# A change to a kernel

A Trainium2 kernel in Tile. Each change is traced through the code before it is run; then its result is given, and at the end why.

## The inputs

From the reference program:

~~~python
D_MODEL = 2048
BATCH = 1
SEQ = 256
DEPTH = 1
CHUNK = 64
Q_BLOCK = 128
N_MEM = 256
HG_HEADS = 16
HG_KDIM = 128
HG_VDIM = D_MODEL // HG_HEADS
HG_K = HG_HEADS * HG_KDIM
HG_V = HG_HEADS * HG_VDIM
MLA_HEADS = 16
Q_LORA = 512
KV_LORA = 512
QK_NOPE = 128
QK_ROPE = 64
V_HEAD = 128
MLA_QK = QK_NOPE + QK_ROPE
MLA_V = MLA_HEADS * V_HEAD
ROPE_THETA = 10000.0
XA_HEADS = 4
XA_HEAD_DIM = 128
XA_WIDTH = XA_HEADS * XA_HEAD_DIM
D_FF = 5632
FFN_RESIDUAL_WEIGHT = 0.5
EPS = 1e-6
IN_SPLITS = (HG_K, HG_K, HG_V, HG_V, Q_LORA, KV_LORA, QK_ROPE, D_MODEL, D_MODEL)
IN_DIM = HG_K + HG_K + HG_V + HG_V + Q_LORA + KV_LORA + QK_ROPE + D_MODEL + D_MODEL
kernel_name = 'hybrid_hgrn2_mla_macaron_sandwich_memory_block'
~~~

The reference program's inputs, by name, type and shape:

~~~text
x: float32 [1, 256, 2048]
mem: float32 [1, 256, 2048]
positions: int32 [1, 256]
hgrn_lb_logits: float32 [2, 2048]
ffn1_pre_g: float32 [1, 2048]
ffn1_w_gate: float32 [1, 2048, 5632]
ffn1_w_up: float32 [1, 2048, 5632]
ffn1_w_down: float32 [1, 5632, 2048]
ffn1_post_g: float32 [1, 2048]
mix_pre_g: float32 [1, 2048]
w_in: float32 [1, 2048, 13376]
hg_norm_g: float32 [1, 2048]
mla_q_norm_g: float32 [1, 512]
mla_w_q_up: float32 [1, 512, 3072]
mla_kv_norm_g: float32 [1, 512]
mla_w_kv_up: float32 [1, 512, 4096]
w_branch_a: float32 [1, 2048, 2048]
w_branch_b: float32 [1, 2048, 2048]
w_out: float32 [1, 2048, 2048]
mix_post_g: float32 [1, 2048]
xa_pre_g: float32 [1, 2048]
xa_mem_g: float32 [1, 2048]
xa_w_q: float32 [1, 2048, 512]
xa_w_k: float32 [1, 2048, 512]
xa_w_v: float32 [1, 2048, 512]
xa_w_o: float32 [1, 512, 2048]
xa_post_g: float32 [1, 2048]
ffn2_pre_g: float32 [1, 2048]
ffn2_w_gate: float32 [1, 2048, 5632]
ffn2_w_up: float32 [1, 2048, 5632]
ffn2_w_down: float32 [1, 5632, 2048]
ffn2_post_g: float32 [1, 2048]
~~~

## The kernel

This version passes the check below.

~~~python
import math
from contextlib import ExitStack
import concourse.bass as bass
import concourse.tile as tile
from concourse import mybir
from concourse._compat import with_exitstack
from concourse.masks import make_identity
F32 = mybir.dt.float32
F32R = mybir.dt.float32r
BF16 = mybir.dt.bfloat16
I32 = mybir.dt.int32
U8 = mybir.dt.uint8
AF = mybir.ActivationFunctionType
ALU = mybir.AluOpType
AX = mybir.AxisListType
P = 128
D = 2048
T = 256
KC = D // P
DFF = 5632
EPS = 1e-6
NBLK = DFF // 256
SEG = ((0, 12), (12, 22))
NEG = -1.0e30
SKEW = 2
HOLD = 1
TAIL = 5
WARM = 12
GCOL = {"ffn1": 0, "mix": 16, "xa": 32, "mem": 48, "ffn2": 64, "qn": 80, "kvn": 84, "hg": 88, "lb0": 104, "lb1": 120}
NGC = 136
GROW = {"ffn1": 0, "mix": 1, "xa": 2, "ffn2": 3}
class Layer:
    def __init__(self, ctx, tc, A):
        self.tc, self.nc, self.A = tc, tc.nc, A
        nc = self.nc
        ep = lambda name, bufs, **k: ctx.enter_context(tc.tile_pool(name=name, bufs=bufs, **k))
        self.cst = ep("cst", 1)
        self.small = ep("small", 4)
        self.wraw = ep("wraw", 4)
        self.wsp = ep("wsp", 3)
        self.xp = ep("xp", 4)
        self.hp = ep("hp", 4)
        self.sl = ep("sl", 1)
        self.t2 = ep("t2", 4)
        self.jk = ep("jk", 1)
        self.gb = ep("gb", 2)
        self.pg = ep("pg", 4, space=bass.MemoryType.PSUM)
        self.pm = ep("pm", 4, space=bass.MemoryType.PSUM)
        self.n = 0
        self.plan, self.at, self.ready = [], 0, 0
        self.spare = {}
        self.last_mm = None
        self.q = []
        self.pending = []
        self.later = []
        self.ident = self.cst.tile([P, P], F32, name="ident")
        make_identity(nc, self.ident)
        self.gc = self.cst.tile([P, NGC], F32, name="gc")
        nc.gpsimd.dma_start(out=self.gc, in_=A["gcol"])
    def nm(self, s):
        self.n += 1
        return f"{s}_{self.n}"
    SLOTS = {"A": 8, "B": 6, "G": 4, "C": 5}
    def slot(self, tag, s="s", dt=F32):
        return self.sl.tile([P, 1024], dt, name=self.nm(s), tag=tag, bufs=self.SLOTS[tag])
    def tmp(self, s="t", dt=F32):
        return self.t2.tile([P, 512], dt, name=self.nm(s), tag="t")
    def tmu(self, s):
        return self.t2.tile([P, 512], F32, name=self.nm(s), tag="u", bufs=3)
    def sm(self, n, s="m"):
        return self.small.tile([P, n], F32, name=self.nm(s), tag=f"sm{n}", bufs=8)
    def bank(self, s="pm"):
        return self.pm.tile([P, 512], F32, name=self.nm(s), tag="m")
    def feed(self, ahead):
        nc = self.nc
        while self.ready < min(self.at + ahead, len(self.plan)):
            src = self.plan[self.ready]
            spare = self.ready in self.spare
            n = src.shape[-1]
            raw = self.wraw.tile([P, n], F32, name=self.nm("raw"), tag="raw")
            nc.sync.dma_start(out=raw, in_=src)
            if spare:
                hi, lo = self.slot(self.spare[self.ready], "whi", F32R), self.slot(self.spare[self.ready], "wlo", F32R)
            else:
                hi = self.wsp.tile([P, n], F32R, name=self.nm("whi"), tag="whi")
                lo = self.wsp.tile([P, n], F32R, name=self.nm("wlo"), tag="wlo")
            self.last_hi = nc.scalar.activation(hi, raw, AF.Copy)
            nc.vector.tensor_tensor(lo, raw, hi.bitcast(F32), ALU.subtract)
            self.q.append((hi, lo))
            self.ready += 1
    def weights(self, behind=False):
        with self.tc.high_priority(), self.tc.issue_after(self.last_lo.ins) if behind else ExitStack():
            self.feed(1)
        self.at += 1
        return self.q.pop(0)
    def gemm(self, act, k0, k1, name="g", head=0, tail=0, warm=0):
        nc = self.nc
        ps = [self.pg.tile([P, 512], F32, name=self.nm(name), tag="g") for _ in range(2)]
        if warm:
            self.keep_warm(ps[1], warm)
        n = (k1 - k0) // 2
        groups = ([range(head)] if head else []) + [range(i, i + 1) for i in range(head, n - tail)] + ([range(n - tail, n)] if tail else [])
        for grp in groups:
            if grp[0] >= head and (grp[0] - head) % 2 == 0:
                self.settle(1)
            w = [self.weights(self.pending and grp[0] > head) for _ in grp]
            if self.later and self.later[0][0] <= self.at:
                with self.tc.issue_after(self.last_hi.ins):
                    self.later.pop(0)[1]()
            ks = [k0 + 2 * t + c for t in grp for c in range(2)]
            order = [(k, m) for k in ks for m in range(2)] if len(ks) == 2 else [(k, m) for m in range(2) for k in ks]
            for k, m in order:
                wh, wl = w[(k - ks[0]) // 2]
                c = slice(512 * ((k - k0) % 2), 512 * ((k - k0) % 2) + 512)
                ah, al = act(k, m)
                nc.tensor.matmul(ps[m], lhsT=ah, rhs=wh[:, c], start=(k == k0), stop=False)
                nc.tensor.matmul(ps[m], lhsT=ah, rhs=wl[:, c], start=False, stop=False)
                self.last_mm = nc.tensor.matmul(ps[m], lhsT=al, rhs=wh[:, c], start=False, stop=(k == k1 - 1))
        self.settle()
        return ps
    def keep_warm(self, ps, n):
        with self.tc.issue_after(self.last_mm.ins) if self.last_mm else ExitStack():
            for _ in range(n):
                self.nc.tensor.matmul(ps[:, :P], lhsT=self.ident, rhs=self.ident, start=True, stop=True)
    def rstd(self, ss, n, width):
        v = self.nc.vector
        a, y, t = self.sm(n, "ra"), self.sm(n, "ry"), self.sm(n, "rt")
        v.tensor_scalar(a, ss, 1.0 / width, EPS, ALU.mult, ALU.add)
        v.tensor_scalar(y.bitcast(I32), a.bitcast(I32), -0.5, 1597463007.0, ALU.mult, ALU.add)
        v.tensor_scalar(a, a, -0.5, None, ALU.mult)
        for i in range(3):
            if n == 1:
                v.scalar_tensor_tensor(t, y, a, y, ALU.mult, ALU.mult)
            else:
                v.tensor_tensor(t, y, y, ALU.mult)
                v.tensor_tensor(t, t, a, ALU.mult)
            v.scalar_tensor_tensor(y, t, 1.5, y, ALU.add, ALU.mult)
        return y
    def rstd_tile(self, ss, m, width):
        s = self.sm(1, "s1")
        self.nc.vector.tensor_reduce(s, ss[:, 4 * m : 4 * m + 4], axis=AX.X, op=ALU.add)
        return self.rstd(s, 1, width)
    def part_split(self, hi, lo, ps, scale=None):
        nc = self.nc
        if scale is not None:
            nc.scalar.activation(hi, ps, AF.Copy, scale=scale)
            nc.vector.scalar_tensor_tensor(lo, ps, scale, hi.bitcast(F32), ALU.mult, ALU.subtract)
        else:
            nc.scalar.activation(hi, ps, AF.Copy)
            nc.vector.tensor_tensor(lo, ps, hi.bitcast(F32), ALU.subtract)
    def gain_split(self, hi, lo, pieces):
        nc = self.nc
        for o, ps, g in pieces:
            ins = nc.scalar.activation(hi[:, o], ps, AF.Identity, scale=self.gc[:, g : g + 1])
        for o, ps, g in pieces:
            self.last_lo = nc.vector.scalar_tensor_tensor(lo[:, o], ps, self.gc[:, g : g + 1], hi[:, o].bitcast(F32), ALU.mult, ALU.subtract)
        return ins
    def turn(self, h, hi, lo):
        nc = self.nc
        b, o = self.tmp("hb"), self.tmp("hT")
        nc.vector.transpose(b, h)
        bv = b.rearrange("p (m c q t) -> p m c q t", m=2, c=2, q=4)
        ov = o.rearrange("p (c m x t) -> p m c x t", c=2, m=2, x=4)
        def strips(x):
            for q in range(4):
                nc.scalar.activation(ov[32 * q : 32 * q + 32, :, :, x, :], bv[32 * x : 32 * x + 32, :, :, q, :], AF.Copy)
        self.defer([lambda x=x: strips(x) for x in range(4)] + [lambda: self.part_split(hi, lo, o)])
    def defer(self, jobs):
        self.later += [(self.at + 3, f) for f in jobs]
    def turn_heads(self, ps, r, name, swap):
        nc = self.nc
        o = self.slot("A", name)
        ov = o.rearrange("p (c m x t) -> p m c x t", c=4, m=2, x=4)
        def strips(b, m, half):
            bv = b.rearrange("p (c q t) -> p c q t", c=4, q=4)
            for x in (2 * half, 2 * half + 1):
                for q in range(4):
                    to, src = ov[32 * q : 32 * q + 32, m, :, x, :], bv[32 * x : 32 * x + 32, :, q, :]
                    if (x + q) % 2 == 0:
                        nc.scalar.activation(to, src, AF.Copy)
                    else:
                        nc.vector.tensor_copy(to, src)
        for m in range(2):
            a, b = self.tmu("ta"), self.tmu("tb")
            nc.scalar.activation(a, ps[m], AF.Identity, scale=r[m])
            nc.vector.transpose(b, a)
            self.defer([lambda b=b, m=(1 - m if swap else m), x=x: strips(b, m, x) for x in range(2)])
        return o
    def block_T(self, hi, lo, x, gcols=None, scale=None):
        for half in range(2):
            ps = self.bank("pT")
            for c in range(2):
                for m in range(2):
                    self.nc.tensor.transpose(
                        ps[:, c * 256 + m * P : c * 256 + m * P + P],
                        x[:, m * 512 + (2 * half + c) * P : m * 512 + (2 * half + c + 1) * P],
                        self.ident,
                    )
            if gcols is None:
                s = slice(512 * half, 512 * half + 512)
                self.part_split(hi[:, s], lo[:, s], ps, scale=scale)
            else:
                k = 2 * half
                ins = self.gain_split(hi, lo, [(slice(256 * (k + c), 256 * (k + c) + 256), ps[:, 256 * c : 256 * c + 256], gcols + k + c) for c in range(2)])
        return ins if gcols is not None else None
    def sumsq(self, ss_col, src, scale=1.0):
        junk = self.jk.tile([P, 512], BF16, name=self.nm("sq"), tag="jk")
        self.nc.scalar.activation(junk[:, : src.shape[-1]], src, AF.Square, scale=scale, accum_out=ss_col)
    def step(self, xs, which, ys=None, post=None):
        nc = self.nc
        hi = [self.hp.tile([P, 1024], F32R, name=self.nm("hh"), tag="hh") for _ in range(4)]
        lo = [self.hp.tile([P, 1024], F32R, name=self.nm("hl"), tag="hl") for _ in range(4)]
        ss = self.sm(8, "ss")
        def add(j, m, a, b):
            if ys is not None:
                v = slice(m * 512 + a, m * 512 + b)
                nc.vector.scalar_tensor_tensor(xs[j][:, v], ys[j][:, v], post[m][0], xs[j][:, v], ALU.mult, ALU.add)
        g0 = GCOL[which]
        for m in range(2):
            for half in range(2):
                add(0, m, 256 * half, 256 * half + 256)
                ps = self.bank("pT")
                for c in range(2):
                    a = m * 512 + (2 * half + c) * P
                    nc.tensor.transpose(ps[:, c * P : c * P + P], xs[0][:, a : a + P], self.ident)
                self.gain_split(hi[0], lo[0], [(slice((2 * half + c) * 256 + m * P, (2 * half + c) * 256 + m * P + P), ps[:, c * P : c * P + P], g0 + 2 * half + c) for c in range(2)])
        first, r, after, los = self.last_lo, [], [], {}
        def block(j):
            with self.tc.issue_after((los[1] if j == 3 else first).ins):
                for m in range(2):
                    if j == 3 and post is not None:
                        post[m][1]()
                    add(j, m, 0, 512)
                last = self.block_T(hi[j], lo[j], xs[j], gcols=g0 + 4 * j)
                los[j] = self.last_lo
                if j == HOLD:
                    after.append(last)
        def factors():
            with self.tc.issue_after(after[0].ins):
                for j in range(4):
                    for m in range(2):
                        self.sumsq(ss[:, m * 4 + j : m * 4 + j + 1], xs[j][:, m * 512 : m * 512 + 512])
            r.extend(self.rstd_tile(ss, m, D) for m in range(2))
        self.pending = [lambda j=j: block(j) for j in range(1, 4)] + [factors]
        return hi, lo, r
    def settle(self, n=4):
        for f in self.pending[:n]:
            f()
        self.pending = self.pending[n:]
    def load_gain(self, which, j):
        g = self.gb.tile([P, 512], F32, name=self.nm("gb"), tag="gb")
        self.nc.gpsimd.dma_start(out=g, in_=self.A["grow"][GROW[which] : GROW[which] + 1, 512 * j : 512 * j + 512].to_broadcast([P, 512]))
        return g
    def postnorm_block(self, j, m, g, y, src, ss, weight):
        self.sumsq(ss[:, m * 4 + j : m * 4 + j + 1], src)
        gain = lambda: self.nc.vector.scalar_tensor_tensor(y, src, weight, g, ALU.mult, ALU.mult)
        if j < 3:
            return gain()
        return self.rstd_tile(ss, m, D), gain
    def ffn(self, st, which, aside=None):
        nc = self.nc
        act, r = self.halves(st[0], st[1]), st[2]
        ys = [None] * 4
        ss, ry = self.sm(8, "ssy"), []
        for si, (b0, b1) in enumerate(SEG):
            quads = []
            for b in range(b0, b1):
                ps = self.gemm(act, 0, KC, "gu", head=SKEW if b == 0 else 0, warm=WARM if b == 0 else 0)
                if (b - b0) % 2 == 0:
                    tag = "A" if len(quads) < 4 else "B"
                    hi, lo = self.slot(tag, "fh", F32R), self.slot(tag, "fl", F32R)
                    quads.append((hi, lo))
                if b == 0 and aside:
                    with self.tc.issue_after(self.last_lo.ins):
                        aside()
                h = self.tmp("h")
                for m in range(2):
                    sg = self.tmu("sg")
                    nc.scalar.activation(sg[:, :256], ps[m][:, :256], AF.Silu, scale=r[m])
                    nc.vector.scalar_tensor_tensor(h[:, m * 256 : m * 256 + 256], ps[m][:, 256:], r[m], sg[:, :256], ALU.mult, ALU.mult)
                s = slice(512 * ((b - b0) % 2), 512 * ((b - b0) % 2) + 512)
                self.turn(h, hi[:, s], lo[:, s])
            fa = self.halves([q[0] for q in quads], [q[1] for q in quads])
            for j in range(4):
                ps = self.gemm(fa, 0, 2 * (b1 - b0), "dn", tail=TAIL if si == 1 and j == 3 else 0)
                if si == 0:
                    ys[j] = self.slot("G", "y")
                    for m in range(2):
                        nc.scalar.activation(ys[j][:, m * 512 : m * 512 + 512], ps[m], AF.Copy)
                else:
                    g = self.load_gain(which, j)
                    for m in range(2):
                        yv = ys[j][:, m * 512 : m * 512 + 512]
                        nc.vector.tensor_tensor(yv, ps[m], yv, ALU.add)
                        ry.append(self.postnorm_block(j, m, g, yv, yv, ss, 0.5))
        return ys, ry[-2:]
    def plan_ffn(self, which):
        gu, dn = self.A[which + "_gu"], self.A[which + "_dn"]
        for b0, b1 in SEG:
            self.plan += [gu[b, t] for b in range(b0, b1) for t in range(KC // 2)]
            self.plan += [dn[j, t] for j in range(4) for t in range(b0, b1)]
        n = len(self.plan)
        self.spare.update({n - 1 - i: "C" if i < 2 else "B" for i in range(4)})
    def load_x(self):
        xs = []
        for j in range(4):
            x = self.xp.tile([P, 1024], F32, name=self.nm("x"), tag="x")
            for m in range(2):
                with self.tc.high_priority():
                    self.nc.sync.dma_start(out=x[:, m * 512 : m * 512 + 512], in_=self.A["x"][m * P : m * P + P, 512 * j : 512 * j + 512])
            xs.append(x)
            with self.tc.high_priority():
                self.feed(2 * j + 2)
        return xs
    def finish(self, xs, ys, post, out):
        for m in range(2):
            for j in range(4):
                if j == 3:
                    post[m][1]()
                s = slice(m * 512, m * 512 + 512)
                self.nc.vector.scalar_tensor_tensor(ys[j][:, s], ys[j][:, s], post[m][0], xs[j][:, s], ALU.mult, ALU.add)
                eng = self.nc.sync if j % 2 == 0 else self.nc.scalar
                eng.dma_start(out=out[m * P : m * P + P, 512 * j : 512 * j + 512], in_=ys[j][:, s])
    def gemm_T(self, act, nk, name="gt"):
        nc = self.nc
        ps = [self.pg.tile([P, 512], F32, name=self.nm(name), tag="g") for _ in range(2)]
        for k in range(nk):
            if k % 2 == 0:
                wh, wl = self.weights()
            ah, al = act(k)
            for f in range(4):
                c = slice(512 * (k % 2) + f * P, 512 * (k % 2) + f * P + P)
                o = ps[f // 2][:, (f % 2) * 256 : (f % 2) * 256 + 256]
                first, last = k == 0 and f % 2 == 0, k == nk - 1 and f % 2 == 1
                nc.tensor.matmul(o, lhsT=wh[:, c], rhs=ah, start=first, stop=False)
                nc.tensor.matmul(o, lhsT=wh[:, c], rhs=al, start=False, stop=False)
                nc.tensor.matmul(o, lhsT=wl[:, c], rhs=ah, start=False, stop=last)
        return ps
    @staticmethod
    def whole(hi, lo):
        return lambda k: (hi[k // 4][:, (k % 4) * 256 : (k % 4) * 256 + 256], lo[k // 4][:, (k % 4) * 256 : (k % 4) * 256 + 256])
    @staticmethod
    def halves(hi, lo):
        return lambda k, m: (
            hi[k // 4][:, (k % 4) * 256 + m * P : (k % 4) * 256 + m * P + P],
            lo[k // 4][:, (k % 4) * 256 + m * P : (k % 4) * 256 + m * P + P],
        )
    def mixer_consts(self):
        nc, v, c = self.nc, self.nc.vector, self.cst
        self.lmask = c.tile([P, 12 * 64], U8, name="lmask")
        for i in range(2):
            lm = self.tmp("lm")
            nc.gpsimd.dma_start(out=lm[:, : 6 * 64], in_=self.A["lmask"][:, 384 * i : 384 * i + 384])
            v.tensor_copy(self.lmask[:, 384 * i : 384 * i + 384], lm[:, : 6 * 64])
        self.cut = c.tile([P, 256], F32, name="cut")
        nc.gpsimd.memset(self.cut, 1.0)
        for i in range(4):
            nc.gpsimd.memset(self.cut[:, 64 * i : 64 * i + 1], 0.0)
        self.amask = c.tile([P, 384], F32, name="amask")
        nc.gpsimd.memset(self.amask, 0.0)
        nc.gpsimd.memset(self.amask[0:64, 64:128], NEG)
        nc.gpsimd.memset(self.amask[0:64, 320:384], NEG)
        x0 = self.gc[:, GCOL["lb0"] : GCOL["lb0"] + 16]
        x1 = self.gc[:, GCOL["lb1"] : GCOL["lb1"] + 16]
        self.la, self.lc = c.tile([P, 16], F32, name="la"), c.tile([P, 16], F32, name="lc")
        m, e0, e1 = (c.tile([P, 16], F32, name=n) for n in ("lbm", "lbe0", "lbe1"))
        v.tensor_tensor(m, x0, x1, ALU.max)
        v.tensor_tensor(self.la, x0, m, ALU.subtract)
        v.tensor_tensor(self.lc, x1, m, ALU.subtract)
        nc.scalar.activation(e0, self.la, AF.Exp)
        nc.scalar.activation(e1, self.lc, AF.Exp)
        v.tensor_tensor(e0, e0, e1, ALU.add)
        nc.scalar.activation(e1, e0, AF.Ln)
        v.tensor_tensor(self.la, self.la, e1, ALU.subtract)
        v.tensor_tensor(self.lc, self.lc, e1, ALU.subtract)
        self.lca = c.tile([P, 16], F32, name="lca")
        v.tensor_tensor(self.lca, self.lc, self.la, ALU.subtract)
        pi = c.tile([P, 2], I32, name="posi")
        nc.gpsimd.dma_start(out=pi, in_=self.A["pos"])
        pf = c.tile([P, 2], F32, name="posf")
        v.tensor_copy(pf, pi)
        fr = c.tile([P, 32], F32, name="freq")
        nc.gpsimd.dma_start(out=fr, in_=self.A["invf"].to_broadcast([P, 32]))
        wk = self.tmp("ang")
        ang, n, tail, w = (wk[:, 64 * i : 64 * i + 64] for i in range(4))
        for m_ in range(2):
            v.tensor_scalar(ang[:, 32 * m_ : 32 * m_ + 32], fr, pf[:, m_ : m_ + 1], None, ALU.mult)
        magic = 12582912.0
        def parts(x, bits, count):
            out = []
            for _ in range(count):
                e = math.floor(math.log2(abs(x)))
                q = 2.0 ** (e - bits + 1)
                pz = math.floor(x / q) * q
                out.append(pz)
                x -= pz
            return out
        big = 2 * math.pi * 4096
        v.tensor_scalar(n, ang, 1.0 / big, magic, ALU.mult, ALU.add)
        v.tensor_scalar(n, n, -magic, None, ALU.add)
        bp = parts(big, 7, 5)
        for p_ in bp[:3]:
            v.scalar_tensor_tensor(ang, n, -p_, ang, ALU.mult, ALU.add)
        v.tensor_scalar(tail, n, -bp[3], None, ALU.mult)
        v.scalar_tensor_tensor(tail, n, -bp[4], tail, ALU.mult, ALU.add)
        v.tensor_scalar(n, ang, 1.0 / (2 * math.pi), magic, ALU.mult, ALU.add)
        v.tensor_scalar(n, n, -magic, None, ALU.add)
        sp = parts(2 * math.pi, 11, 4)
        for p_ in sp[:2]:
            v.scalar_tensor_tensor(ang, n, -p_, ang, ALU.mult, ALU.add)
        v.tensor_tensor(ang, ang, tail, ALU.add)
        for p_ in sp[2:]:
            v.scalar_tensor_tensor(ang, n, -p_, ang, ALU.mult, ALU.add)
        lim = 3.1415925
        self.sin2, self.cos2 = c.tile([P, 2, 64], F32, name="sin2"), c.tile([P, 2, 64], F32, name="cos2")
        for k, dst in ((0, self.sin2), (1, self.cos2)):
            if k == 1:
                v.tensor_scalar(ang, ang, math.pi / 2, None, ALU.add)
            v.tensor_scalar(w, ang, math.pi, None, ALU.is_gt)
            v.scalar_tensor_tensor(ang, w, -2 * math.pi, ang, ALU.mult, ALU.add)
            v.tensor_scalar(w, ang, -math.pi, None, ALU.is_lt)
            v.scalar_tensor_tensor(ang, w, 2 * math.pi, ang, ALU.mult, ALU.add)
            v.tensor_scalar(w, ang, lim, -lim, ALU.min, ALU.max)
            for h in range(2):
                nc.scalar.activation(dst[:, :, 32 * h : 32 * h + 32], w.rearrange("p (m f) -> p m f", m=2), AF.Sin)
    def rotary(self, out, src, m, nh):
        v = self.nc.vector
        a, b = self.tmp("ra"), self.tmp("rb")
        av, bv = (t[:, : nh * 64].rearrange("p (h d) -> p h d", d=64) for t in (a, b))
        cb = self.cos2[:, m : m + 1, :].to_broadcast([P, nh, 64])
        sb = self.sin2[:, m : m + 1, :].to_broadcast([P, nh, 64])
        v.tensor_tensor(av, src, cb, ALU.mult)
        v.tensor_tensor(bv, src, sb, ALU.mult)
        v.tensor_tensor(out[:, :, 0:32], av[:, :, 0:32], bv[:, :, 32:64], ALU.subtract)
        v.tensor_tensor(out[:, :, 32:64], av[:, :, 32:64], bv[:, :, 0:32], ALU.add)
    def latent(self, ps, r, gkey):
        nc = self.nc
        c, ss = self.slot("C", "c"), self.sm(2, "ss")
        for m in range(2):
            nc.scalar.activation(c[:, m * 512 : m * 512 + 512], ps[m], AF.Identity, scale=r[m])
            self.sumsq(ss[:, m : m + 1], ps[m], scale=r[m])
        r2 = self.rstd(ss, 2, 512)
        for m in range(2):
            nc.vector.tensor_scalar(c[:, m * 512 : m * 512 + 512], c[:, m * 512 : m * 512 + 512], r2[:, m : m + 1], None, ALU.mult)
        hi, lo = self.slot("B", "ch", F32R), self.slot("B", "cl", F32R)
        self.block_T(hi, lo, c, gcols=GCOL[gkey])
        return [hi], [lo]
    def key_pe(self, act, r):
        nc = self.nc
        ps = self.bank("kpe")
        wh, wl = self.weights()
        for k in range(KC):
            ah, al = act(k)
            c = slice(64 * k, 64 * k + 64)
            nc.tensor.matmul(ps[:64, :256], lhsT=wh[:, c], rhs=ah, start=(k == 0), stop=False)
            nc.tensor.matmul(ps[:64, :256], lhsT=wh[:, c], rhs=al, start=False, stop=False)
            nc.tensor.matmul(ps[:64, :256], lhsT=wl[:, c], rhs=ah, start=False, stop=(k == KC - 1))
        kt = self.tmp("kt")
        nc.vector.tensor_copy(kt[:64, :256], ps[:64, :256])
        pk = self.bank("pk")
        for m in range(2):
            nc.tensor.transpose(pk[:, m * 64 : m * 64 + 64], kt[:64, m * P : m * P + P], self.ident[:64, :64])
        kr = self.tmp("kr")
        k2 = self.tmp("k2")
        for m in range(2):
            nc.scalar.activation(kr[:, m * 64 : m * 64 + 64], pk[:, m * 64 : m * 64 + 64], AF.Identity, scale=r[m])
            for h in range(2):
                o = k2[:, m * P + h * 64 : m * P + h * 64 + 64].rearrange("p (h d) -> p h d", h=1)
                self.rotary(o, kr[:, m * 64 : m * 64 + 64].rearrange("p (h d) -> p h d", h=1), m, 1)
        pt = self.bank("pT")
        for m in range(2):
            nc.tensor.transpose(pt[:, m * P : m * P + P], k2[:, m * P : m * P + P], self.ident)
        self.kpeT = self.cst.tile([P, 512], F32, name="kpeT")
        nc.gpsimd.memset(self.kpeT, 0.0)
        for h in range(2):
            nc.vector.tensor_copy(self.kpeT[64 * h : 64 * h + 64, 256 * h : 256 * h + 256], pt[64 * h : 64 * h + 64, :256])
    def query_pe(self, ps):
        nc = self.nc
        out = self.slot("B", "qpeT")
        rot = [self.tmp("qr") for _ in range(2)]
        for m in range(2):
            self.rotary(rot[m].rearrange("p (h d) -> p h d", d=64), ps[m].rearrange("p (h d) -> p h d", d=64), m, 8)
        for half in range(2):
            pt = self.bank("pT")
            for c in range(2):
                for m in range(2):
                    nc.tensor.transpose(pt[:, c * 256 + m * P : c * 256 + m * P + P], rot[m][:, (2 * half + c) * P : (2 * half + c + 1) * P], self.ident)
            nc.scalar.activation(out[:, 512 * half : 512 * half + 512], pt, AF.Copy)
        return out
    def copies(self, ps, engine, tag="C"):
        out = self.slot(tag, "cp")
        for i in range(2):
            if engine == 0:
                self.nc.scalar.activation(out[:, 512 * i : 512 * i + 512], ps[i], AF.Copy)
            else:
                self.nc.vector.tensor_copy(out[:, 512 * i : 512 * i + 512], ps[i])
        return out
    def attend(self, g, qn, kn, qpe, value):
        nc = self.nc
        scale = 192.0 ** -0.5
        probs = []
        for h in range(4):
            c = 256 * h
            kc = 256 * (h % 2)
            pc = 256 * ((4 * g + h) // 2 % 4)
            ps = self.bank("sc")
            for m, n0 in ((0, 0), (1, P)):
                w = P + P * m
                o = ps[:, n0 : n0 + w]
                nc.tensor.matmul(o, lhsT=qn[:, c + m * P : c + m * P + P], rhs=kn[:, c : c + w], start=True, stop=False)
                nc.tensor.matmul(o, lhsT=qpe[:, pc + m * P : pc + m * P + P], rhs=self.kpeT[:, kc : kc + w], start=False, stop=True)
            s = self.tmp("s")
            nc.vector.scalar_tensor_tensor(s[:, :384], ps[:, :384], scale, self.amask, ALU.mult, ALU.add)
            mx, sums = self.sm(2, "mx"), self.sm(2, "su")
            for m, n0 in ((0, 0), (1, P)):
                nc.vector.tensor_reduce(mx[:, m : m + 1], s[:, n0 : n0 + P + P * m], axis=AX.X, op=ALU.max)
            nc.vector.tensor_scalar(mx, mx, -1.0, None, ALU.mult)
            for m, n0 in ((0, 0), (1, P)):
                sv = s[:, n0 : n0 + P + P * m]
                nc.scalar.activation(sv, sv, AF.Exp, bias=mx[:, m : m + 1], accum_out=sums[:, m : m + 1])
            nc.vector.reciprocal(sums, sums)
            for m, n0 in ((0, 0), (1, P)):
                sv = s[:, n0 : n0 + P + P * m]
                nc.vector.tensor_scalar(sv, sv, sums[:, m : m + 1], None, ALU.mult)
            probs.append(s)
        v = value()
        pts = []
        for h in range(4):
            pts.append(self.tmp("pT"))
            pt = self.bank("pT")
            for i in range(3):
                nc.tensor.transpose(pt[:, i * P : i * P + P], probs[h][:, i * P : i * P + P], self.ident)
            nc.scalar.activation(pts[h][:, :384], pt[:, :384], AF.Copy)
        hi, lo = self.slot("A", "obh", F32R), self.slot("A", "obl", F32R)
        for hp in range(2):
            po = self.bank("po")
            for hh in range(2):
                h = 2 * hp + hh
                o = po[:, hh * 256 : hh * 256 + 256]
                nc.tensor.matmul(o, lhsT=v[:, h * P : h * P + P], rhs=pts[h][:, 0:256], start=True, stop=False)
                nc.tensor.matmul(o[:, P:], lhsT=v[:, 512 + h * P : 512 + h * P + P], rhs=pts[h][:, 256:384], start=False, stop=True)
            self.part_split(hi[:, 512 * hp : 512 * hp + 512], lo[:, 512 * hp : 512 * hp + 512], po)
        return hi, lo
    def hgrn_units(self, g, act, r):
        nc = self.nc
        q = self.turn_heads(self.gemm(act, 0, KC, "hq"), r, "q", True)
        ps = self.gemm(act, 0, KC, "og")
        og = self.slot("A", "og")
        for m in range(2):
            nc.scalar.activation(og[:, m * 512 : m * 512 + 512], ps[m], AF.Identity, scale=r[m])
        f = self.turn_heads(self.gemm(act, 0, KC, "hf"), r, "f", False)
        ps = self.gemm(act, 0, KC, "hv")
        v = self.slot("A", "v")
        for m in range(2):
            nc.scalar.activation(v[:, m * 512 : m * 512 + 512], ps[m], AF.Identity, scale=r[m])
        nc.scalar.activation(q, q, AF.Silu)
        nc.scalar.activation(og, og, AF.Silu)
        return q, f, v, og
    def hgrn(self, g, q, f, v, og):
        nc, V, S = self.nc, self.nc.vector, self.nc.scalar
        h4 = lambda t: t.rearrange("p (h t) -> p h t", h=4)
        heads = [(slice(256 * h, 256 * h + 256), slice(4 * g + h, 4 * g + h + 1)) for h in range(4)]
        t1, t2 = self.slot("C", "t1"), self.slot("C", "t2")
        S.activation(t1, f, AF.Abs)
        pre = self.tc.keep_in_program_order(S.preload_act_table_set("natural_log_exp_and_others"))
        with self.tc.issue_after(pre.ins):
            S.activation(t1, t1, AF.Exp, scale=-1.0)
        S.activation(t1, t1, AF.Ln, bias=1.0)
        V.scalar_tensor_tensor(t1, f, 0.0, t1, ALU.min, ALU.subtract)
        for c, h in heads:
            S.activation(t2[:, c], t1[:, c], AF.Abs, bias=self.lca[:, h])
        S.activation(t2, t2, AF.Exp, scale=-1.0)
        S.activation(t2, t2, AF.Ln, bias=1.0)
        V.tensor_tensor(f, t1, f, ALU.subtract)
        for c, h in heads:
            V.tensor_scalar(t1[:, c], t1[:, c], self.lc[:, h], self.la[:, h], ALU.add, ALU.max)
        e = self.slot("C", "e")
        for c, h in heads:
            S.activation(e[:, c], f[:, c], AF.Exp, bias=self.lc[:, h])
        V.tensor_tensor(t1, t1, t2, ALU.add)
        b = self.slot("C", "b")
        for c, h in heads:
            V.tensor_tensor_scan(b[:, c], self.cut, t1[:, c], 0.0, ALU.mult, ALU.add)
        for c, h in heads:
            V.scalar_tensor_tensor(f[:, c], f[:, c], self.lc[:, h], b[:, c], ALU.add, ALU.subtract)
        sc = self.slot("C", "sc")
        for half in range(2):
            ps = self.bank("dg")
            for j in range(4):
                c = slice(512 * half + j * P, 512 * half + j * P + P)
                cq = slice(512 * half + (j ^ 1) * P, 512 * half + (j ^ 1) * P + P)
                nc.tensor.matmul(ps[:, j * P : j * P + P], lhsT=e[:, c], rhs=q[:, cq], start=True, stop=True)
            V.tensor_tensor(
                sc[:, 512 * half : 512 * half + 512].rearrange("p (j t) -> p j t", j=4),
                ps.rearrange("p (j t) -> p j t", j=4),
                self.ident.rearrange("p (o t) -> p o t", o=1).to_broadcast([P, 4, P]),
                ALU.mult,
            )
        for li, B in enumerate((1, 2, 4, 8, 16, 32, 64)):
            n = 64 // B
            pair = lambda t: t.rearrange("p (h x n w b) -> p h x n w b", h=4, x=2, w=2, b=B)
            flat = lambda t: t.rearrange("p (n w b) -> p n w b", w=2, b=B)
            bv, qv = pair(b), flat(q)
            k1, kq = e, self.slot("C", "e")
            ev, kv = pair(kq), flat(kq)
            if B == 1:
                for x in range(2):
                    S.activation(ev[:, :, x, :, 1, :], pair(t1)[:, :, 1 - x, :, 1, :], AF.Exp)
                S.activation(kv[:, :, 0, :], flat(k1)[:, :, 0, :], AF.Copy)
            else:
                ref = flat(b)[:, :, 0, B - 1 : B].to_broadcast([P, 512 // B, B])
                V.tensor_tensor(kv[:, :, 0, :], flat(f)[:, :, 0, :], ref, ALU.add)
                if B < 64:
                    for x in range(2):
                        V.tensor_tensor(
                            ev[:, :, x, :, 1, :], bv[:, :, 1 - x, :, 1, :],
                            bv[:, :, 1 - x, :, 0, B - 1 : B].to_broadcast([P, 4, n, B]), ALU.subtract,
                        )
                    S.activation(kq, kq, AF.Exp)
                else:
                    S.activation(kv[:, :, 0, :], kv[:, :, 0, :], AF.Exp)
                    for x in range(2):
                        S.activation(ev[:, :, x, :, 1, :], bv[:, :, 1 - x, :, 1, :], AF.Exp)
            V.tensor_tensor(kv[:, :, 1, :], kv[:, :, 1, :], qv[:, :, 1, :], ALU.mult)
            ps = self.bank("lv")
            for h in range(4):
                c = 256 * h
                nc.tensor.matmul(ps[:, h * P : h * P + P], lhsT=kq[:, c : c + P], rhs=kq[:, c + P : c + 2 * P], start=True, stop=True)
            pv = ps.rearrange("p (h n w b) -> p h n w b", h=4, w=2, b=B)
            if B < 64:
                for x in range(2):
                    c0 = 128 * li + 64 * x
                    mk = self.lmask[:, c0 : c0 + 64].rearrange("p (n b) -> p n b", b=B).unsqueeze(1).to_broadcast([P, 4, n, B])
                    V.copy_predicated(pair(sc)[:, :, x, :, 1 - x, :], mk, pv[:, :, :, 1 - x, :])
            else:
                S.activation(pair(sc)[0:64, :, 0, 0, 1, :], pv[0:64, :, 0, 1, :], AF.Copy)
                S.activation(pair(sc)[64:128, :, 1, 0, 0, :], pv[64:128, :, 0, 0, :], AF.Copy)
        scB = self.tmp("scB")
        pt = self.bank("pT")
        for h in range(4):
            nc.tensor.transpose(pt[:, h * P : h * P + P], sc[:, (2 * h + 1) * P : (2 * h + 2) * P], self.ident)
        S.activation(scB, pt, AF.Copy)
        c4 = lambda t: t.rearrange("p (h c t) -> p h c t", h=4, c=4)
        e = self.slot("C", "e")
        ev, bv, fv = c4(e), c4(b), c4(f)
        last = lambda c: bv[:, :, c, 63:64]
        l01 = self.sm(4, "l01")
        V.tensor_tensor(l01.unsqueeze(2), last(0), last(1), ALU.add)
        V.tensor_tensor(ev[:, :, 0, :], fv[:, :, 0, :], l01.unsqueeze(2).to_broadcast([P, 4, 64]), ALU.add)
        V.tensor_tensor(ev[:, :, 1, :], fv[:, :, 1, :], last(1).to_broadcast([P, 4, 64]), ALU.add)
        V.tensor_copy(ev[:, :, 2, :], bv[:, :, 2, :])
        V.tensor_tensor(ev[:, :, 3, :], bv[:, :, 3, :], last(2).to_broadcast([P, 4, 64]), ALU.add)
        S.activation(e, e, AF.Exp)
        qx, sx = self.tmp("qx"), self.tmp("sx")
        V.tensor_tensor(qx.rearrange("p (h t) -> p h t", h=4), h4(q)[:, :, :P], h4(e)[:, :, P:], ALU.mult)
        ps = self.bank("lx")
        for h in range(4):
            nc.tensor.matmul(ps[:, h * P : h * P + P], lhsT=e[:, 256 * h : 256 * h + P], rhs=qx[:, h * P : h * P + P], start=True, stop=True)
        S.activation(sx, ps, AF.Copy)
        po = [self.bank("o") for _ in range(2)]
        ss = self.sm(8, "sso")
        for m in range(2):
            for h in range(4):
                o = po[m][:, h * P : h * P + P]
                c = slice(h * P, h * P + P)
                nc.tensor.matmul(o, lhsT=scB[:, c] if m else sc[:, 2 * h * P : 2 * h * P + P], rhs=v[:, m * 512 + h * P : m * 512 + h * P + P], start=True, stop=(m == 0))
                if m == 1:
                    nc.tensor.matmul(o, lhsT=sx[:, c], rhs=v[:, c], start=False, stop=True)
            for h in range(4):
                self.sumsq(ss[:, 4 * m + h : 4 * m + h + 1], po[m][:, h * P : h * P + P])
        ro = self.rstd(ss, 8, P)
        on = self.slot("C", "on")
        for m in range(2):
            for h in range(4):
                c = slice(m * 512 + h * P, m * 512 + h * P + P)
                S.activation(on[:, c], po[m][:, h * P : h * P + P], AF.Identity, scale=ro[:, 4 * m + h : 4 * m + h + 1])
        V.tensor_tensor(on, on, og, ALU.mult)
        tag = "B" if g < 3 else "C"
        hi, lo = self.slot(tag, "oah", F32R), self.slot(tag, "oal", F32R)
        self.block_T(hi, lo, on, gcols=GCOL["hg"] + 4 * g)
        return hi, lo
    def gate(self, act, rh, tag):
        ps = self.gemm(act, 0, KC, "gate")
        o = self.slot(tag, "gt")
        for m in range(2):
            self.nc.scalar.activation(o[:, m * 512 : m * 512 + 512], ps[m], AF.Tanh, scale=rh[:, m : m + 1])
        return o
    def mixer(self, st):
        nc, V = self.nc, self.nc.vector
        hh, hl, r = st
        act, actT = self.halves(hh, hl), self.whole(hh, hl)
        cqT = self.latent(self.gemm(act, 0, KC, "cq", head=SKEW, warm=WARM), r, "qn")
        ckT = self.latent(self.gemm(act, 0, KC, "ck"), r, "kvn")
        rh = self.sm(2, "rh")
        for m in range(2):
            V.tensor_scalar(rh[:, m : m + 1], r[m], 0.5, None, ALU.mult)
        qpe = [self.query_pe(self.gemm(self.halves(*cqT), 0, 4, "qr")) for _ in range(2)]
        self.key_pe(actT, r)
        ob = []
        for g in range(4):
            qn = self.copies(self.gemm_T(self.whole(*cqT), 4, "qn"), 0)
            kn = self.copies(self.gemm_T(self.whole(*ckT), 4, "kn"), 1)
            value = lambda: self.copies(self.gemm(self.halves(*ckT), 0, 4, "vv"), 0, "G")
            ob.append(self.attend(g, qn, kn, qpe[g // 2], value))
        gb = [self.gate(act, rh, "G") for _ in range(4)]
        oa = []
        ys = gb
        oba = self.halves([o[0] for o in ob], [o[1] for o in ob])
        for j in range(4):
            ps = self.gemm(oba, 0, KC, "bb")
            for m in range(2):
                s = slice(m * 512, m * 512 + 512)
                V.scalar_tensor_tensor(gb[j][:, s], gb[j][:, s], 1.0, ps[m], ALU.add, ALU.mult)
        for g in range(4):
            gr = self.hgrn_units(g, act, r)
            oa.append(self.hgrn(g, *gr))
        ga = [self.gate(act, rh, "A") for _ in range(4)]
        oaa = self.halves([o[0] for o in oa], [o[1] for o in oa])
        hi = [self.hp.tile([P, 1024], F32R, name=self.nm("yh"), tag="hh") for _ in range(4)]
        lo = [self.hp.tile([P, 1024], F32R, name=self.nm("yl"), tag="hl") for _ in range(4)]
        for j in range(4):
            ps = self.gemm(oaa, 0, KC, "ba")
            for m in range(2):
                s = slice(m * 512, m * 512 + 512)
                V.scalar_tensor_tensor(ga[j][:, s], ga[j][:, s], 1.0, ps[m], ALU.add, ALU.mult)
                V.tensor_tensor(ys[j][:, s], ys[j][:, s], ga[j][:, s], ALU.add)
            self.block_T(hi[j], lo[j], ys[j], scale=0.5)
        mT = self.memory()
        return self.project(self.halves(hi, lo), KC, "mix"), mT
    def project(self, act, nk, which):
        ss, ry, ys = self.sm(8, "ssy"), [], []
        for j in range(4):
            ps = self.gemm(act, 0, nk, "wo", tail=min(SKEW, nk // 2) if j == 3 else 0)
            y = self.slot("G", "yo")
            g = self.load_gain(which, j)
            for m in range(2):
                ry.append(self.postnorm_block(j, m, g, y[:, m * 512 : m * 512 + 512], ps[m], ss, 1.0))
            ys.append(y)
        return ys, ry[-2:]
    def plan_mixer(self):
        A = self.A
        win = lambda u: [A["win"][u, t] for t in range(KC // 2)]
        pl = win(16) + win(17)
        short = lambda k, j: [A[k][j, t] for t in range(2)]
        pl += short("qup_r", 0) + short("qup_r", 1) + [A["wkpe"]]
        for g in range(4):
            pl += short("qup_n", g) + short("kup", g) + short("vup", g)
        for j in range(4):
            pl += win(22 + j)
        group = lambda g: win(g) + win(12 + g) + win(4 + g) + win(8 + g)
        full = lambda k: [A[k][j, t] for j in range(4) for t in range(KC // 2)]
        pl += full("wbb") + group(0) + group(1) + group(2) + group(3)
        for j in range(4):
            pl += win(18 + j)
        pl += full("wba") + full("wo")
        self.plan += pl
    def memory(self):
        nc = self.nc
        ms = []
        for j in range(4):
            x = self.slot("B", "mem")
            for m in range(2):
                nc.sync.dma_start(out=x[:, m * 512 : m * 512 + 512], in_=self.A["mem"][m * P : m * P + P, 512 * j : 512 * j + 512])
            ms.append(x)
        ss = self.sm(8, "ss")
        for j in range(4):
            for m in range(2):
                self.sumsq(ss[:, m * 4 + j : m * 4 + j + 1], ms[j][:, m * 512 : m * 512 + 512])
        s2 = self.sm(2, "s2")
        nc.vector.tensor_reduce(s2, ss.rearrange("p (m j) -> p m j", m=2), axis=AX.X, op=ALU.add)
        r = self.rstd(s2, 2, D)
        hi, lo = [], []
        for j in range(4):
            for m in range(2):
                s = slice(m * 512, m * 512 + 512)
                nc.scalar.activation(ms[j][:, s], ms[j][:, s], AF.Identity, scale=r[:, m : m + 1])
            hi.append(self.slot("A", "mh", F32R))
            lo.append(self.slot("A", "ml", F32R))
            self.block_T(hi[j], lo[j], ms[j], gcols=GCOL["mem"] + 4 * j)
        return hi, lo
    def xattn(self, st, mT):
        nc, V, S = self.nc, self.nc.vector, self.nc.scalar
        self.settle()
        hh, hl, r = st
        scale = 128.0 ** -0.5
        rs, nrs = self.sm(2, "rs"), self.sm(2, "nrs")
        for m in range(2):
            V.tensor_scalar(rs[:, m : m + 1], r[m], scale, None, ALU.mult)
            V.tensor_scalar(nrs[:, m : m + 1], r[m], -scale, None, ALU.mult)
        kT = self.copies(self.gemm_T(self.whole(*mT), KC, "xk"), 1)
        qT = self.copies(self.gemm_T(self.whole(hh, hl), KC, "xq"), 0)
        probs = []
        for h in range(4):
            c = 256 * h
            ps = self.bank("sc")
            for m in range(2):
                nc.tensor.matmul(ps[:, 256 * m : 256 * m + 256], lhsT=qT[:, c + m * P : c + m * P + P], rhs=kT[:, c : c + 256], start=True, stop=True)
            mx, su = self.sm(2, "mx"), self.sm(2, "su")
            V.tensor_reduce(mx, ps.rearrange("p (m k) -> p m k", m=2), axis=AX.X, op=ALU.max)
            V.tensor_tensor(mx, mx, nrs, ALU.mult)
            s = self.tmp("s")
            for m in range(2):
                S.activation(s[:, 256 * m : 256 * m + 256], ps[:, 256 * m : 256 * m + 256], AF.Exp, scale=rs[:, m : m + 1], bias=mx[:, m : m + 1], accum_out=su[:, m : m + 1])
            V.reciprocal(su, su)
            for m in range(2):
                V.tensor_scalar(s[:, 256 * m : 256 * m + 256], s[:, 256 * m : 256 * m + 256], su[:, m : m + 1], None, ALU.mult)
            probs.append(s)
        pts = []
        for h in range(4):
            pts.append(self.tmp("pT"))
            pt = self.bank("pT")
            for kt in range(2):
                for m in range(2):
                    nc.tensor.transpose(pt[:, kt * 256 + m * P : kt * 256 + m * P + P], probs[h][:, m * 256 + kt * P : m * 256 + kt * P + P], self.ident)
            S.activation(pts[h], pt, AF.Copy)
        v = self.copies(self.gemm(self.halves(*mT), 0, KC, "xv"), 0)
        hi, lo = self.slot("B", "xoh", F32R), self.slot("B", "xol", F32R)
        po = [self.bank("po") for _ in range(2)]
        for kt in range(2):
            for h in range(4):
                nc.tensor.matmul(
                    po[h // 2][:, (h % 2) * 256 : (h % 2) * 256 + 256], lhsT=v[:, kt * 512 + h * P : kt * 512 + h * P + P],
                    rhs=pts[h][:, kt * 256 : kt * 256 + 256], start=(kt == 0 and h % 2 == 0), stop=(kt == 1 and h % 2 == 1),
                )
        for hp in range(2):
            self.part_split(hi[:, 512 * hp : 512 * hp + 512], lo[:, 512 * hp : 512 * hp + 512], po[hp])
        return self.project(self.halves([hi], [lo]), 4, "xa")
    def plan_xattn(self):
        A = self.A
        for k in ("xak", "xaq", "xav"):
            self.plan += [A[k][0, t] for t in range(KC // 2)]
        self.plan += [A["xao"][j, t] for j in range(4) for t in range(2)]
        n = len(self.plan)
        self.spare.update({n - 1: "C", n - 2: "C"})
@with_exitstack
def kernel_body(ctx, tc, A, out):
    L = Layer(ctx, tc, A)
    L.plan_ffn("ffn1")
    L.plan_mixer()
    L.plan_xattn()
    L.plan_ffn("ffn2")
    xs = L.load_x()
    y = L.ffn(L.step(xs, "ffn1"), "ffn1", L.mixer_consts)
    y, mT = L.mixer(L.step(xs, "mix", *y))
    y = L.xattn(L.step(xs, "xa", *y), mT)
    y = L.ffn(L.step(xs, "ffn2", *y), "ffn2")
    L.finish(xs, *y, out)
def kernel(**inputs):
    import numpy as np
    import concourse.bacc as bacc
    from concourse.bass_utils import run_bass_kernel_spmd
    get = lambda n: np.asarray(inputs[n])
    w = lambda n: get(n)[0]
    def pack(a):
        k, n = a.shape
        return np.ascontiguousarray(a.reshape(k // 256, 2, P, n // 512, 512).transpose(3, 0, 2, 1, 4)).reshape(n // 512, k // 256, P, 1024)
    def pair(a, b):
        k = a.shape[0]
        return pack(np.concatenate([a.reshape(k, -1, 256), b.reshape(k, -1, 256)], axis=2).reshape(k, -1))
    col = lambda a: a.reshape(-1, P).T
    win = w("w_in")
    ends = np.cumsum([0, 2048, 2048, 2048, 2048, 512, 512, 64, 2048, 2048])
    sec = [win[:, ends[i] : ends[i + 1]] for i in range(9)]
    qup = w("mla_w_q_up").reshape(512, 16, 192)
    kvup = w("mla_w_kv_up").reshape(512, 16, 256)
    lb = get("hgrn_lb_logits")
    freq = np.array(
        [1065353216, 1061157137, 1058010522, 1054337179, 1050798235, 1047712803, 1043732615, 1040747895,
         1036831949, 1033475085, 1030116802, 1026341397, 1023510243, 1019364175, 1016180025, 1012562930,
         1008981770, 1005959600, 1001931932, 998911607, 995049016, 991652109, 988353832, 984533390,
         981668463, 977573004, 974350870, 970790693, 967166816, 964208661, 960132947, 957076594], np.int32,
    ).view(np.float32).reshape(1, 32)
    lmask = np.zeros((P, 6, 2, 64), np.float32)
    for li, B in enumerate((1, 2, 4, 8, 16, 32)):
        for i in range(64):
            blk = i // B
            lmask[blk * 2 * B : blk * 2 * B + B, li, 0, i] = 1
            lmask[blk * 2 * B + B : blk * 2 * B + 2 * B, li, 1, i] = 1
    arrays = {
        "x": get("x")[0],
        "mem": get("mem")[0],
        "pos": get("positions")[0].reshape(2, P).T,
        "invf": freq,
        "lmask": lmask.reshape(P, 768),
        "gcol": np.concatenate(
            [col(w(n)) for n in ("ffn1_pre_g", "mix_pre_g", "xa_pre_g", "xa_mem_g", "ffn2_pre_g", "mla_q_norm_g", "mla_kv_norm_g", "hg_norm_g")]
            + [col(lb[0]), col(lb[1])], axis=1,
        ),
        "grow": np.stack([w(n) for n in ("ffn1_post_g", "mix_post_g", "xa_post_g", "ffn2_post_g")]),
        "ffn1_gu": pair(w("ffn1_w_gate"), w("ffn1_w_up")),
        "ffn1_dn": pack(w("ffn1_w_down")),
        "ffn2_gu": pair(w("ffn2_w_gate"), w("ffn2_w_up")),
        "ffn2_dn": pack(w("ffn2_w_down")),
        "win": np.concatenate([pack(sec[i]) for i in (0, 1, 2, 3, 4, 5, 7, 8)]),
        "wkpe": sec[6].reshape(KC, P, 64).transpose(1, 0, 2).reshape(P, 1024),
        "qup_n": pack(qup[:, :, :128].reshape(512, 2048)),
        "qup_r": pack(qup[:, :, 128:].reshape(512, 1024)),
        "kup": pack(kvup[:, :, :128].reshape(512, 2048)),
        "vup": pack(kvup[:, :, 128:].reshape(512, 2048)),
        "wba": pack(w("w_branch_a")),
        "wbb": pack(w("w_branch_b")),
        "wo": pack(w("w_out")),
        "xaq": pack(w("xa_w_q")),
        "xak": pack(w("xa_w_k")),
        "xav": pack(w("xa_w_v")),
        "xao": pack(w("xa_w_o")),
    }
    nc = bacc.Bacc("TRN2", target_bir_lowering=False, num_devices=1)
    feed, A = {}, {}
    for n, a in arrays.items():
        a = np.ascontiguousarray(a)
        feed[f"in_{n}_dram"] = a
        A[n] = nc.dram_tensor(f"in_{n}_dram", a.shape, mybir.dt.from_np(a.dtype), kind="ExternalInput").ap()
    out = nc.dram_tensor("out_0_dram", (T, D), F32, kind="ExternalOutput").ap()
    with tile.TileContext(nc, schedule_with_timeline_sim=True) as tc:
        kernel_body(tc, A, out)
    res = run_bass_kernel_spmd(nc, [feed], core_ids=[0])
    return res.results[0]["out_0_dram"].reshape(1, T, D)
~~~

## The check

Each version is built for the chip and then run in the instruction-level simulator with its race detector on. The run must end, and the outputs must be finite and agree with the reference within bounds. A version can fail by a data race, a semaphore race, a deadlock, NaN or inf, wrong values, a read of memory that it has not written, or a refusal by the build. The simulator fills memory that was never written with NaN and refuses most reads of bytes that still belong to an earlier tile. Tile gives a tile its slot at its first write; tiles of one tag take their slots in the order in which the code first writes them, while other ready work may be reordered; a deadlock over slots is found when the kernel is built.

## Change 1, to the kernel above

~~~diff
--- before.py
+++ after.py
@@ -41,7 +41,7 @@
         self.xp = ep("xp", 4)
         self.hp = ep("hp", 4)
         self.sl = ep("sl", 1)
-        self.t2 = ep("t2", 4)
+        self.t2 = ep("t2", 5)
         self.jk = ep("jk", 1)
         self.gb = ep("gb", 2)
         self.pg = ep("pg", 4, space=bass.MemoryType.PSUM)
@@ -66,7 +66,7 @@
     def tmp(self, s="t", dt=F32):
         return self.t2.tile([P, 512], dt, name=self.nm(s), tag="t")
     def tmu(self, s):
-        return self.t2.tile([P, 512], F32, name=self.nm(s), tag="u", bufs=3)
+        return self.t2.tile([P, 512], F32, name=self.nm(s), tag="u", bufs=2)
     def sm(self, n, s="m"):
         return self.small.tile([P, n], F32, name=self.nm(s), tag=f"sm{n}", bufs=8)
     def bank(self, s="pm"):
~~~

### Trace

1. Hunk 1 changes the default depth of pool `t2` from 4 to 5. Only `tmp` (tag "t", `[P, 512]` F32) inherits it. Hunk 2 changes `tmu` (tag "u", same shape) from `bufs=3` to `bufs=2`. No PSUM bank, index or hand-written semaphore is altered.

2. Space: a slot is 512 * 4 = 2048 bytes per partition. Before: 4 * 2048 + 3 * 2048 = 14336. After: 5 * 2048 + 2 * 2048 = 14336. The total for `t2` is unchanged.

3. Tag "t": can a fifth slot break anything? In `turn`, `h`, `b` and `o` hold three slots and the next block's `h` a fourth. In `attend`, four `probs` fill four slots and `pts[0]` may now take the fifth before `probs[0]` is released. Each tile still has its own writes before its reads, and the extra slot removes one wait per reuse without adding any.

4. Tag "u" in `ffn`: `sg = self.tmu("sg")` is written by the Silu activation and read by the next `scalar_tensor_tensor`. For b=0, m=0 takes u0 and m=1 takes u1; at b=1, m=0 needs u0, whose only reader was at b=0. Block 21 follows the same pattern. `turn` takes its tiles from "t". Two slots suffice here.

5. Tag "u" in `turn_heads`: per m, `a` is written from `ps[m]`, `nc.vector.transpose(b, a)` reads it, and `b` is read by deferred `strips`. With three slots: a0=u0, b0=u1, a1=u2, b1=u0. With two: a0=u0, b0=u1, a1=u0 once transpose 0 is done, and b1 must take u1, held by b0 until both of its strips jobs are done. Those jobs are traced inside the next gemm, after the transpose that writes b1. Can this be a cycle?

6. Trip for "hq", `at`=N at `defer`. All four jobs carry N+3. Gemm "og" has 8 one-tile groups. Group 0 leaves `at`=N+1, group 2 leaves N+3 and pops b0/x0; group 3 pops b0/x1, groups 4 and 5 pop b1/x0 and b1/x1. So b0's last read is traced in group 3.

7. What do b0's strips need? They need transpose 0, output `o` (tag "A"), and on ScalarE `issue_after(self.last_hi.ins)`. That activation needs a raw tile and a `whi` slot. With three `whi` slots, the tile used in group 2 may wait for an earlier hi tile's matmuls, at most those of the preceding groups. The og matmuls need `hh`/`hl`, weights and two "g" banks.

8. Do those banks depend on b1? Four "g" banks alternate in pairs. "og" takes the pair from the gemm before "hq": for g=0 that is "bb" j=3, read by `V.scalar_tensor_tensor`; for g>0 it is the previous "hv", read by the v activations. Neither reads b1. The "hq" pair is released by the a0 and a1 activations, and a1 needs only transpose 0. The weight `lo` subtract on VectorE also has no dependence on b1.

9. VectorE is FIFO on the chip, so a transpose for b1 placed ahead of b0's `tensor_copy` strips would hang. Its slot does not exist until b0 is released, however, so it is not ready at scheduling; the copies and weight subtracts are ready and may be placed first. The strips do not read b1, and b0 and b1 remain first-written in their code order. The graph has no cycle.

10. Second call, "hf": a0f needs u0 from a1q, released by transpose b1q, which follows b0q's strips in "og". b0f needs u1 from b1q, whose strips are in og groups 4 and 5. b1f waits for b0f's strips in "hv" groups 2 and 3. The "hv" banks come from "og", read by the `og` activations into a tag "A" slot. Of its eight slots, q, og, f and v use four per group; at g=0 the eight `ob` tiles are released after "bb", and at g=2 the slots of g=0 return after `hgrn(0)`. No b1f link appears.

11. Last trip, g=3, and `keep_in_program_order` on the table preload: all strips are traced in "og" and "hv", before `hgrn` and before that preload. Nothing on ScalarE ahead of it depends on work behind it. The final f strips land in "hv" group 5 of 0..7, so none are left over.

12. Values: `o` is fully covered by the same strips as before, over both m and all x and q. The activation and transpose operands keep their engines, shapes and memories. Reuse of u1 is ordered by b0's ScalarE and VectorE readers.

13. Weighing: the riskiest access is the write of b1 into b0's slot before b0's readers are traced. It is closed by `self.defer(...)` together with `self.later.pop(0)[1]()` in the next gemm, whose banks, weights and ordering edge are independent of b1. The remaining risk is a scheduler that will not pass the blocked transpose. The forecast is a pass, with a build-time slot deadlock as the main alternative.

Verdict before the run: it passes the check (chance of passing: 77 in 100).

### Result

The version passed the check.

## Why change 1 passed

A near version deadlocked:

~~~text
DeadlockException: Deadlock detected!
Tile gb_2646_14424 (needed by I-14425, InstDMACopy from kernel.py::252) is waiting for a slot of tag 'gb' of pool 'gb' (bufs=2); all of that tag's slots are held by gb_2586_14114, gb_2616_14269.
Tile qr_1172_6443 (needed by I-6454, InstTensorTensor from kernel.py::434) is waiting for a slot of tag 't' of pool 't2' (bufs=3); all of that tag's slots are held by qr_1171_6442, ra_1175_6450, rb_1176_6451.
Tile vv_1357_7384 (needed by I-7392, InstMatmult from kernel.py::116) is waiting for a slot of tag 'g' of pool 'pg' (bufs=4); all of that tag's slots are held by kn_1332_7251, kn_1333_7252, qr_1179_6468, qr_1180_6469.
[cut]
~~~

From that version to this one:

~~~diff
--- before.py
+++ after.py
@@ -42,5 +42,5 @@
         self.hp = ep("hp", 4)
         self.sl = ep("sl", 1)
-        self.t2 = ep("t2", 3)
+        self.t2 = ep("t2", 5)
         self.jk = ep("jk", 1)
         self.gb = ep("gb", 2)
@@ -67,5 +67,5 @@
         return self.t2.tile([P, 512], dt, name=self.nm(s), tag="t")
     def tmu(self, s):
-        return self.t2.tile([P, 512], F32, name=self.nm(s), tag="u", bufs=4)
+        return self.t2.tile([P, 512], F32, name=self.nm(s), tag="u", bufs=2)
     def sm(self, n, s="m"):
         return self.small.tile([P, n], F32, name=self.nm(s), tag=f"sm{n}", bufs=8)
~~~

The rule comes from the code and the build's slot rule: each tag must cover the next tile together with the tiles whose last readers depend on that tile's first write.

In `query_pe`, the calls for `m = 0` and `m = 1` run before any transpose. `rot[0]` stays live, since in each bank `pt` its `c = 1` transpose is written after the `c = 0` transpose of `rot[1]`. Meanwhile the second `rotary` needs its `a`, its `b` and `rot[1]`, because `v.tensor_tensor(out[:, :, 0:32], av[:, :, 0:32], bv[:, :, 32:64], ALU.subtract)` writes `rot[1]` while reading both. That is four slots of tag "t". With `bufs=3` the message shows exactly this: `qr_1172_6443` waits while `qr_1171_6442`, `ra_1175_6450` and `rb_1176_6451` hold all three. The `vv` and `gb` waits are likely later effects. `self.t2 = ep("t2", 5)` exceeds the need.

Tag "u" at two is the tightest reduced place. In `turn_heads`, `nc.vector.transpose(b, a)` needs two slots together. `a` of `m = 1` can follow the first `a`. `b` of `m = 1` must follow the first `b`, whose readers are deferred but need only that `b`, the output tile and the next gemm's progress. `self.later.pop(0)[1]()` emits them there, ahead of the strips that read the second `b`, and that gemm's matmuls and weight loads do not read it.

On a chip. No chip run of this version is shown, and a pass in the simulator leaves that open.

The trace in hindsight. Steps 5 to 10 decided it: two "u" slots serve `turn_heads`, because the deferred strips depend on nothing that needs the second `b`.

Step 3: "`h`, `b` and `o` hold three slots" is false. The strips that first write `o` read `b`, so `transpose(b, h)`, the last reader of `h`, has finished; the need is two. Its claim that `pts[0]` may take the fifth slot before `probs[0]` is released is false too: the activation that first writes `pts[0]` reads `pt`, so the three transposes that are the last readers of `probs[0]` have finished. Step 3 also passed over the four-slot places, `query_pe` and `key_pe` (where `kr`, `a` and `b` are live at the first write of `k2`), though its argument from an added slot covers a move from four to five.

The recount in step 6 holds: jobs marked N+3 pop in groups 2 to 5. The pass settles the doubt in steps 9 and 13 about the scheduler passing the blocked transpose: the build found an order with two slots.

To carry over. When slots move between two tags of a Tile pool, count for each tag the tiles live at once at its tightest place, including readers deferred into a later gemm, and check that those readers need nothing behind the waiting first write.
